# A change to a kernel

A Trainium2 kernel in raw Bass. Each change is traced through the code before it is run; then its result is given, and at the end why.

## The inputs

From the reference program:

~~~python
D_MODEL = 1024
BATCH = 1
SEQ = 512
DEPTH = 1
DEC_BATCH = 1
DEC_SEQ = 1024
PAST_LEN = 128
HEAD_DIM = 64
N_HEADS = D_MODEL // HEAD_DIM
A_HEADS = N_HEADS // 2
A_KV_HEADS = 2
A_GROUP = A_HEADS // A_KV_HEADS
A_RADIUS = 128
B_HEADS = N_HEADS - A_HEADS
B_DILATIONS = ((128, 1), (512, 4), (2048, 16))
A_WIDTH = A_HEADS * HEAD_DIM
A_KV_WIDTH = A_KV_HEADS * HEAD_DIM
B_WIDTH = B_HEADS * HEAD_DIM
MIX_WIDTH = A_WIDTH + B_WIDTH
IN_WIDTH = A_WIDTH + 2 * A_KV_WIDTH + 3 * B_WIDTH
N_EXPERTS = 16
N_GROUPS = 4
EXPERTS_PER_GROUP = N_EXPERTS // N_GROUPS
TOP_K = 2
D_EXPERT = 256
D_SHARED = 256
DEEPNORM_ALPHA = (2 * DEPTH) ** 0.25
DEEPNORM_BETA = (8 * DEPTH) ** -0.25
LN_EPS = 1e-5
RMS_EPS = 1e-6
kernel_name = "hybrid_bidir_window_dilated_moe_encoder"
_drawn_inputs = setup_inputs
def setup_inputs(seed: int = 0) -> dict:
    key = jax.random.key(seed)
    ks = jax.random.split(key, 22)
    nrm = jax.random.normal
    f32 = jnp.float32
    col_scale = jnp.concatenate([
        jnp.ones((A_WIDTH + A_KV_WIDTH,), f32),
        jnp.full((A_KV_WIDTH,), DEEPNORM_BETA, f32),
        jnp.ones((2 * B_WIDTH,), f32),
        jnp.full((B_WIDTH,), DEEPNORM_BETA, f32)])
    return {
        "x_prompt": nrm(ks[0], (BATCH, SEQ, D_MODEL), f32),
        "x_sample": nrm(ks[1], (DEC_BATCH, DEC_SEQ, D_MODEL), f32),
        "w_in": nrm(ks[2], (DEPTH, D_MODEL, IN_WIDTH), f32) * D_MODEL ** -0.5 * col_scale,
        "sink_a": nrm(ks[3], (DEPTH, A_HEADS), f32),
        "norm_a": 1.0 + 0.02 * nrm(ks[4], (DEPTH, A_WIDTH), f32),
        "norm_b": 1.0 + 0.02 * nrm(ks[5], (DEPTH, B_WIDTH), f32),
        "w_out": nrm(ks[6], (DEPTH, MIX_WIDTH, D_MODEL), f32) * MIX_WIDTH ** -0.5 * DEEPNORM_BETA,
        "ln1_g": 1.0 + 0.02 * nrm(ks[7], (DEPTH, D_MODEL), f32),
        "ln1_b": 0.02 * nrm(ks[8], (DEPTH, D_MODEL), f32),
        "w_router": nrm(ks[9], (D_MODEL, N_EXPERTS), f32) * D_MODEL ** -0.5,
        "router_bias": 0.01 * nrm(ks[10], (N_EXPERTS,), f32),
        "w_gate": nrm(ks[11], (DEPTH, N_EXPERTS, D_MODEL, D_EXPERT), f32) * D_MODEL ** -0.5,
        "w_up": nrm(ks[12], (DEPTH, N_EXPERTS, D_MODEL, D_EXPERT), f32) * D_MODEL ** -0.5,
        "w_down": nrm(ks[13], (DEPTH, N_EXPERTS, D_EXPERT, D_MODEL), f32) * D_EXPERT ** -0.5 * DEEPNORM_BETA,
        "ws_gate": nrm(ks[14], (DEPTH, D_MODEL, D_SHARED), f32) * D_MODEL ** -0.5,
        "ws_up": nrm(ks[15], (DEPTH, D_MODEL, D_SHARED), f32) * D_MODEL ** -0.5,
        "ws_down": nrm(ks[16], (DEPTH, D_SHARED, D_MODEL), f32) * D_SHARED ** -0.5 * DEEPNORM_BETA,
        "ln2_g": 1.0 + 0.02 * nrm(ks[17], (DEPTH, D_MODEL), f32),
        "ln2_b": 0.02 * nrm(ks[18], (DEPTH, D_MODEL), f32),
    }
def setup_inputs(seed=0):
    import zlib
    import numpy as np
    out = dict(_drawn_inputs(seed))
    spreads = {}
    factors = {}
    for name, (base, spread) in spreads.items():
        noise = np.random.default_rng([zlib.crc32(name.encode()), seed]).standard_normal(out[name].shape)
        drawn = base * np.exp(spread * noise) if base else spread * noise
        out[name] = __import__('jax').numpy.asarray(drawn.astype(out[name].dtype))
    for name, factor in factors.items():
        out[name] = (out[name] * factor).astype(out[name].dtype)
    return out
~~~

## The kernel

This version passes the check below. Parts that the changes do not touch are left out, as marked.

~~~python
import numpy as np
import concourse.bass as bass
from concourse import mybir
from contextlib import ExitStack
FP32 = mybir.dt.float32
FP32R = mybir.dt.float32r
I32 = mybir.dt.int32
U32 = mybir.dt.uint32
ALU = mybir.AluOpType
ACT = mybir.ActivationFunctionType
AX = mybir.AxisListType
P = 128
D = 1024
KD = D // P
SEQS = ((0, 512), (512, 1024))
TOKENS = 1536
TILES = TOKENS // P
# ... lines 18 to 28 left out
ST = 256
EARLY = 3
LATE = TOKENS // ST - EARLY
RT = 224
R1 = RT - P
SLOT_TILES = (2 * TOKENS + NE * (RT - 1)) // RT // 2 * 2 + 2
MIN_PAIRS = -(-2 * TOKENS // RT) // 2
# ... lines 36 to 42 left out
GT = 512
# ... lines 44 to 86 left out
def encoder_layer(nc, x, w_in, sink, norm_a, norm_b, w_out, ln1_g, ln1_b, w_router, router_bias,
                  w_gate, w_up, w_down, ws_gate, ws_up, ws_down, ln2_g, ln2_b,
                  tab_a, tab_1, tab_2, const, out):
    vb_d = nc.dram_tensor("vb_scratch", (TOKENS, 512), FP32, kind="Internal").ap()
    vb1_d = nc.dram_tensor("vb1_scratch", (TOKENS, 512), FP32, kind="Internal").ap()
# ... lines 92 to 97 stand in the diff
        def isb(name, *shape):
            return ctx.enter_context(nc.sbuf_tensor(name, list(shape), I32))
# ... lines 100 to 114 left out
        keep = ctx.enter_context(nc.sbuf_tensor("keep", [P, 1089], FP32))
        take, _ = cut(keep)
# ... lines 117 to 140 left out
        def split_pair(stack, name, words):
            return [stack.enter_context(nc.sbuf_tensor(name + part, [P, words], FP32R))
# ... lines 143 to 145 left out
        def plain(a):
            return a.bitcast(FP32)
        GU = KD * 2 * DE
        with ExitStack() as phase:
# ... lines 150 to 159 left out
            with ExitStack() as part:
                wv_hi, wv_lo = split_pair(part, "w_v", KD * 640)
                a_work = part.enter_context(nc.sbuf_tensor("a_work", [P, 3 * D + KD * 640 + D], FP32))
                take, _ = cut(a_work)
# ... lines 164 to 173 left out
            tB_t = phase.enter_context(nc.sbuf_tensor("tB", [P, 2 * 256 + 2 * 384], FP32))
# ... lines 175 to 180 left out
            take, _ = cut(tB_t)
            t1 = take(2, 256)
            t2 = take(2, 384)
            b_work = phase.enter_context(nc.sbuf_tensor("b_work", [P, 7088], FP32))
            take, _ = cut(b_work)
# ... lines 186 to 189 left out
            ost = [take(4, 2, OW) for _ in range(3)]
            zeros = take(256)
        with ExitStack() as phase:
            w_o_t = phase.enter_context(nc.sbuf_tensor("w_o", [P, 2 * KD * D], FP32R))
            w_o = w_o_t[:].rearrange("p (k s n) -> p k s n", s=2, n=D)
            oT_hi, oT_lo = split_pair(phase, "oT", 2 * D)
# ... lines 196 to 202 stand in the diff
            res = take(D)
            x1T_flat = take(D)
# ... lines 205 to 224 left out
        with ExitStack() as phase:
            phase.enter_context(nc.sbuf_tensor("xg2_space", [P, 8 * D], FP32))
            xg2 = split_pair(phase, "xgT2", KD * 2 * P)
        d_work = ctx.enter_context(nc.sbuf_tensor("d_work", [P, (TILES + 4) * D], FP32))
        take, _ = cut(d_work)
        base = take(TILES, D)
        xg = take(2, D)
# ... lines 232 to 238 left out
        with ExitStack() as phase:
# ... lines 240 to 244 left out
            r_work = phase.enter_context(nc.sbuf_tensor(
                "r_work", [P, 2 * GU - 2 * THIRD * (P + 3 * COLS) - 2 * TILES], FP32))
            take, _ = cut(r_work)
# ... lines 248 to 276 left out
        xg1 = split_pair(ctx, "xgT", KD * 2 * P)
        wd_lo = ctx.enter_context(nc.sbuf_tensor("w_dn_lo", [P, 2 * D], FP32R))
        tail_t = ctx.enter_context(nc.sbuf_tensor("tail", [P, 512], FP32))
# ... lines 280 to 285 stand in the diff
        w_gu = (gu0, gu1)
        take, _ = cut(raw_gu_t)
# ... lines 288 to 294 left out
        Z_ORDER = (0, 1, 2, 3, 4, 6, 7, 5, 8, 9, 10, 11)
        Z_BN, Z_ACT = Z_ORDER[0:1], Z_ORDER[1:]
# ... lines 297 to 304 left out
        bank = [ctx.enter_context(nc.psum_tensor(f"bank{b}", [P, 512], FP32)) for b in range(8)]
        names = """ones_ready id_loaded c_loaded x_ld0 x_ld1 xt_half xs_half xts_half xt_made xts_ready
# ... lines 307 to 312 left out
            lg_made lg_ready lgexp_done
            rows_ld rows1_ld base_ld acc_st acc_copied wg_ld0 wg_ld1 wd_ld wg_hi wg_lo wd_hi wd_lo xgT_made xg_hi xg_lo gx_made sg_ready
            hx_made h_hi h_lo dx_made y_read0 y_read1 y_st0 y_st1
# ... lines 316 to 322 stand in the diff
        kinds = []
# ... lines 324 to 360 left out
        BLOCKS = [(0, g) for g in range(3)] + [(k, g) for g in range(3) for k in (1, 2)]
# ... lines 362 to 389 left out
        LATE0 = EARLY + 6
        def gu_slot(s, n):
            return 1 if n < EARLY else 0 if n >= LATE0 else 1 - s
        def half_rows(n, half):
            return R1 if half and EARLY <= n < LATE0 else P
        def hidden(a, n):
# ... lines 396 to 402 stand in the diff
        PROJ_BANK_LAST = PROJ_BANK
        @block.sync
        def _(sp):
# ... lines 406 to 412 left out
            def wait(sem, value):
                sp.wait_ge(S[sem], value)
                if not isinstance(value, int):
                    sp.sem_inc(S["steps_begun"], 1)
# ... lines 417 to 427 left out
            def load_qa(i, m):
                wait("wq_lo", 2 * m)
                load_w(QA0 + i * HD, QA0 + 256 + i * HD)
            def load_qb(i, m):
                wait("wq_lo", 2 * m)
                load_w(QB0 + i * P, QB0 + HD + i * P)
            def load_kb(i, m):
                wait("wq_lo", 2 * m)
# ... lines 436 to 463 left out
            def dup(n, what, g, slot, keys):
                wait("proj_ready", n + 1)
                cols = slice(GT * g, GT * g + GT)
                for half in range(2):
                    rows = slice(HD * half, HD * half + HD)
                    for part in range(2):
                        src = plain(stage[part][rows, :])
# ... lines 471 to 515 left out
            def store_o(b, i):
                kind, g = BLOCKS[b]
# ... lines 518 to 533 left out
            def pair(i, last):
# ... lines 535 to 600 left out
                if not last:
                    wait("qk_made", i * UNITS + 56)
                    dup_pair(7, i)
                store_o(7, i)
                if not last:
                    wait("qk_made", i * UNITS + 68)
                    load_qb(i + 1, 3 * i + 6)
                    wait("biased", i * UNITS + 72)
                    sp.dma_start(t1, tab_1[i + 1]).then_inc(S["t1_loaded"], 16)
                    sp.dma_start(t2, tab_2[i + 1]).then_inc(S["t2_loaded"], 16)
                if last:
                    wait("qk_made", i * UNITS + 68)
# ... lines 613 to 618 left out
            wait("o_ready", 18 * PAIRS)
# ... lines 620 to 627 left out
            def c_step(t, s, ok):
                if ok(2) and not (isinstance(t, int) and t < 2):
                    sp.wait_ge(S["merged"], t + 1)
                    sp.dma_start(odt[s], od_t[t + 2]).then_inc(od_ld[s], 16)
# ... lines 632 to 653 stand in the diff
                if q > 1:
                    sp.wait_ge(S["xgT_made"], 2)
# ... lines 656 to 661 stand in the diff
                sp.wait_ge(S[f"x1_st{h}"], 16 * (TILES // 2))
# ... lines 663 to 668 stand in the diff
            for half in range(2):
                load_raw_gu(w_gate[first], w_up[first], half)
            sp.wait_ge(S["table_ready"], 1)
            more = sp.value_load(more_i[0:1, 0:1], min_val=MIN_PAIRS - 2, max_val=SLOT_TILES // 2 - 2)
# ... lines 673 to 676 left out
            def load_gu(j):
                e = sp.value_load(ej_i[0:1, bass.ds(j, 1)], min_val=0, max_val=NE - 1)
                for half in range(2):
                    sp.wait_ge(S["wg_lo"], j * KD + (KD // 2 + KD // 2 * half))
                    load_raw_gu(w_gate[e], w_up[e], half)
            with sp.Fori(0, more * 2 + 3) as j:
                load_gu(j + 1)
                load_d(j)
            for half in range(2):
# ... lines 686 to 701 stand in the diff
            sp.dma_start(ln2b, ln2_b.partition_broadcast(P)).then_inc(S["ln2_loaded"], 16)
# ... lines 703 to 708 stand in the diff
                sp.wait_ge(S["fin_ready"], n + 1)
                sp.dma_start(out_t[t], base[:, t, :]).then_inc(S["out_st0"], 16)
            sp.wait_ge(S["out_st0"], 16 * TILES)
        @block.tensor
        def _(pe):
            def transposes(src, banks, sem, rows=P):
# ... lines 715 to 737 left out
            def vpart(t, k, c):
                s = t % 2
                o, c0, c1 = ((bank[4 + s][:, 0:384], 0, 384), (bank[6 + s][:, 0:256], 384, 640))[c]
                x_hi, x_lo = (xT[:, t // 4, part, k, P * (t % 4):P * (t % 4) + P] for part in range(2))
# ... lines 742 to 792 left out
            KEYS = {0: (3, 0), 24: (4, 2), 40: (6, 2)}
            QUERIES = {0: (1, 5), 8: (2, 5), 16: (3, 5), 24: (4, 5), 40: (5, 5), 56: (6, 5)}
            def qk(u, i, last):
                kind, half, q_hi, q_lo, k, n, tab, v = kinds[u]
                if u in KEYS:
                    first, per = KEYS[u]
                    pe.wait_ge(S["dup_done"], 64 * (first + (i * 3 if u else 0)))
                if u in QUERIES:
                    first, per = QUERIES[u]
# ... lines 802 to 809 left out
            def pT(u, i, last):
                kind, half, q_hi, q_lo, k, n, tab, v = kinds[u]
# ... lines 812 to 818 left out
            def pv(u, i):
                kind, half, q_hi, q_lo, k, n, tab, v = kinds[u]
# ... lines 821 to 880 left out
            pe.wait_ge(S["o_ready"], 18 * PAIRS)
# ... lines 882 to 890 stand in the diff
                elif n > EARLY:
                    pe.wait_ge(S["g_ld"], (q - EARLY) * 32 - 16)
                elif n == 1:
                    pe.wait_ge(S["rows1_ld"], 16)
                else:
                    pe.wait_ge(S["rows_ld"], 16 * (n // 2 + 1))
                if n == EARLY + 2 and half:
                    pe.wait_ge(S["hx_made"], EARLY + 2)
                    transposes(src[:, half, :], bank[0:2], S["xgT_made"], R1)
                    return
                if n == EARLY and half:
                    pe.wait_ge(S["hx_made"], EARLY)
                    transposes(src[:, half, :], bank[0:2], S["xgT_made"], R1)
                    return
                if n == 2 and half:
                    transposes(src[:, half, :], bank[5:7], S["xgT_made"])
                    return
                if n > 0 or half:
                    pe.wait_ge(S["xg_lo"], 2 * q + half)
                else:
                    pe.wait_ge(S["oT_lo"], TILES)
                if n == EARLY and half == 0:
                    pe.wait_ge(S["table_ready"], 1)
                transposes(src[:, half, :], bank[5:7] if n == 0 else bank[2:4], S["xgT_made"],
                           half_rows(n, half))
# ... lines 916 to 929 left out
            def x1t(t, s, first=False, banks=bank[2:4]):
# ... lines 931 to 936 stand in the diff
                if not first:
# ... lines 938 to 942 left out
            def c_step(t, s, ok, n):
                op(t, s, n == 1, (lambda: dxt(rows0, 1, 0, 0)) if n == TILES - 1 else None)
                if ok(-2):
                    x1t(t - 2, s, n == 2)
                if ok(2):
                    if n == 1:
                        pe.wait_ge(S["res_done"], 1)
                    ot(t + 2, s)
                if n == TILES - 2:
                    dxt(rows0, 0, 0, 0)
                if ok(-3):
                    rt(t - 3, n == 3)
            for n in range(OP_UNITS, 2 * KD):
                op_first(n)
# ... lines 957 to 969 stand in the diff
                    pe.wait_ge(S["sg_ready"], q)
                else:
# ... lines 972 to 985 stand in the diff
                        last.then_inc(S["gx_made"], 1)
                    if after is not None:
                        after(f)
            def ddn(q, s, half, n):
# ... lines 990 to 998 left out
                for k in range(2):
                    for c in range(2):
                        a, b = s * 512 + k * 256 + half * P, k * D + 512 * c
                        last = three(bank[4 + 2 * half + c][0:rows, :], h_hi[:, a:a + rows], h_lo[:, a:a + rows],
# ... lines 1003 to 1009 stand in the diff
                    if f == 0:
                        x1t(TILES - 2, 0, banks=bank[5:7])
# ... lines 1012 to 1016 left out
                    if f == 2:
                        rt(TILES - 1)
                        dxt(src, 1, q + 1, n + 1)
                def first_routed(f):
                    if f in (1, 2):
                        dxt(src, f - 1, q + 1, n + 1)
                def first_late(f):
# ... lines 1024 to 1033 stand in the diff
                    for half in range(2):
                        dxt(src, half, q + 1, n + 1)
                    ddn(q - 1, 1 - s, 1, n - 1)
                    return
                if not last and among is None:
# ... lines 1039 to 1089 left out
            more = pe.value_load(more_i[0:1, 0:1], min_val=MIN_PAIRS - 2, max_val=SLOT_TILES // 2 - 2)
# ... lines 1091 to 1122 left out
        def _(act):
            def copy(o, i):
                return nc.scalar.activation(o, i, ACT.Copy)
# ... lines 1126 to 1195 left out
            STAGE_FREE = [("dup_q", 2), ("dup_q", 3), ("dup_q", 4), ("dup_done", 5), ("dup_done", 6),
                          ("dup_q", 5), ("dup_q", 6), ("dup_done", 7)]
            def stage_free(n, i):
                what, first = STAGE_FREE[n] if i + n else ("dup_done", 4)
# ... lines 1200 to 1262 left out
            def high(dst, at, step, banks, sem, rows=P):
# ... lines 1264 to 1266 left out
                copy(view[:, 4:8, :], banks[1][:].rearrange("p (k c) -> p k c", c=P)[:, :, 0:rows]).then_inc(sem, 1)
            def oT_high(t, s, banks=bank[5:7]):
                act.wait_ge(S["oT_made"], t + 1)
                high(oT_hi, s * D, P, banks, S["oT_hi"])
            def lg(t):
                act.wait_ge(S["lg_made"], t + 1)
                copy(logits[:, t, :], bank[4][:, 0:NE]).then_inc(S["lg_ready"], 1)
# ... lines 1274 to 1279 stand in the diff
            def xg_high(q, half, n, banks=bank[2:4]):
                act.wait_ge(S["xgT_made"], 2 * q + half + 1)
                high(xg_of(n)[0], half * P, 2 * P, banks, S["xg_hi"], half_rows(n, half))
            def c_step(t, s, ok, n=4):
                if ok(1):
                    oT_high(t + 1, 1 - s, bank[4:6] if n == 1 else bank[5:7])
                if ok(2) and n > 1:
                    merge_exp(t + 2)
                if ok(-4):
                    lg(t - 4)
                if ok(-3):
                    x1t(t - 3)
                if ok(2):
                    norm(t + 2, s, x1s[:, 1, 0:512] if n == 1 else bank[7][:])
                if n == TILES - 1:
                    xg_high(0, 0, 0, bank[5:7])
                if ok(-1) and ok(0):
                    store_x1(t - 1, 1 - s)
            def gu_high(n_k, k, w):
                nc.scalar.activation(w[0][:, bass.ds(k * 512, 512)], raw_gu.rearrange("p k f -> p (k f)")
                                     [:, bass.ds(k * 512, 512)], ACT.Copy).then_inc(S["wg_hi"], 1)
# ... lines 1301 to 1310 left out
            c_step(1, 1, lambda d: d < 3 and d >= -1, 1)
            act.wait_ge(S["wg_ld0"], 32)
            act.wait_ge(S["wg_ld1"], 32)
            act.wait_ge(S["y_zeroed"], 32)
# ... lines 1315 to 1326 stand in the diff
                    act.wait_ge(S["idm_made"], 3)
                    act.wait_ge(S["table_ready"], 1)
                act.wait_ge(S["gx_made"], q - 1)
# ... lines 1330 to 1333 left out
            def dn_split(q, n):
# ... lines 1335 to 1341 left out
                for c in range(4):
                    copy(wd_hi[:, 512 * c:512 * c + 512], flat[:, 512 * c:512 * c + 512]).then_inc(S["wd_hi"], 1)
            def y_rows(q, half):
# ... lines 1345 to 1347 left out
                if isinstance(q, int) and q == EARLY:
                    act.wait_ge(S["xgT_made"], 2 * EARLY + 4)
# ... lines 1350 to 1357 left out
            def store_early():
                for tile in range(EARLY):
                    for half in range(2):
                        act.wait_ge(S["y_read0" if half == 0 else "y_read1"], tile + 1)
                    act.dma_start(acc_two[tile], base[:, 2 * tile:2 * tile + 2, :]).then_inc(S["acc_st"], 16)
            def rows_hit(n):
# ... lines 1364 to 1370 left out
                act.drain()
# ... lines 1372 to 1379 stand in the diff
                    y_rows(q - 2, 1)
                if EARLY <= n - 1 <= LATE0:
                    dn_split(q - 1, n - 1)
                if EARLY < n + 1 <= LATE0:
# ... lines 1384 to 1392 left out
                if n == LATE0 + 1:
                    act.wait_ge(S["ln2_loaded"], 32)
                    copy(ident_r, ident)
                    copy(b_hi, ln2b).then_inc(S["b_split"], 1)
# ... lines 1397 to 1412 left out
                if n == LATE0 + 1:
                    act.wait_ge(S["wg_lo"], (q - (EARLY - 2)) * KD - KD)
# ... lines 1415 to 1419 left out
                act.wait_ge(S["gate_made"], q + 1)
# ... lines 1421 to 1427 stand in the diff
                if n == EARLY - 1:
# ... lines 1429 to 1435 stand in the diff
            def z_stats(t):
                c = slice(t, t + 1)
                act.wait_ge(S[f"rows_ld{t}"], acc_loaded(t))
                if t >= 2 * EARLY:
                    act.wait_ge(S["y_read0" if t % 2 == 0 else "y_read1"], more * 2 + (EARLY + 5 + t // 2 - EARLY))
# ... lines 1441 to 1462 left out
            more = act.value_load(more_i[0:1, 0:1], min_val=MIN_PAIRS - 2, max_val=SLOT_TILES // 2 - 2)
# ... lines 1464 to 1469 left out
            def scales(n, t):
                act.wait_ge(S["z_rstd"], Z_ORDER.index(t) + 1)
                copy_scaled = nc.scalar.activation(zdiag[:, n, :], ident, ACT.Copy, scale=rstd2[:, t:t + 1])
                copy_scaled.then_inc(S["z_scales"], 1)
            def rows_out(n, t):
                act.wait_ge(S["z_summed"], n + 1)
# ... lines 1476 to 1490 left out
        def _(dve):
# ... lines 1492 to 1498 left out
            def xt(t):
                dve.wait_ge(S["xs_hi"], t + 1)
                for c in range(2):
                    hi, lo = (xT[:, t // 4, part, 4 * c:4 * c + 4, P * (t % 4):P * (t % 4) + P] for part in range(2))
# ... lines 1503 to 1510 left out
            def proj_low(n, b, mod4):
                dve.wait_ge(S["proj_hi"], n + 1)
                lo, sums = by_place(stage[1][:], bank[b][:], mod4)
                hi, _ = by_place(stage[0][:], bank[b][:], mod4)
                V.tensor_tensor(lo, sums, plain(hi), ALU.subtract).then_inc(S["proj_ready"], 1)
            def xt_part(t, c):
                dve.wait_ge(S["xs_hi" if c else "xs_half"], t + 1)
                hi, lo = (xT[:, 0, part, 4 * c:4 * c + 4, P * t:P * t + P] for part in range(2))
# ... lines 1519 to 1551 left out
            def bias(u, i, last):
                kind, half, q_hi, q_lo, k, n, tab, v = kinds[u]
# ... lines 1554 to 1641 left out
            def merge_max(t, s, n):
# ... lines 1643 to 1649 left out
                V.tensor_tensor(mD[:, 3, :], mM[:, 0, :], nsink, ALU.subtract).then_inc(S["merge_need"], 1)
# ... lines 1651 to 1662 left out
            def merge_rows(t, s, parts=(0, 1, 2, 3)):
# ... lines 1664 to 1671 left out
                    V.tensor_tensor(om_of(t, s)[:, 0:512].rearrange("p (h e) -> p h e", e=HD), heads(s)[:, 0, :, 0:HD],
                                    mW[:, 0, :].unsqueeze(2).to_broadcast([P, 8, HD]), ALU.mult)
# ... lines 1674 to 1679 stand in the diff
                low(lo, hi, half * P, 2 * P, banks, S["xg_lo"], half_rows(n, half))
            def c_step(t, s, m, ok, n=4):
                if ok(-1):
                    residual(t - 1, 1 - s, (m + s) * 16, bank[6:8] if n == 1 else bank[0:2])
                if ok(2) and n > 1:
                    merge_max(t + 2, s, m * 16 + 32)
                if ok(1):
                    oT_low(t + 1, 1 - s, bank[4:6] if n == 1 else bank[5:7])
                if ok(2) and n > 1:
                    merge_factors(t + 2, s)
# ... lines 1690 to 1695 stand in the diff
                    ln1_stats(t - 1, 1 - s)
                    ln1_apply(t - 1, 1 - s, None if isinstance(t, int) and t < 3 else (m + s - 1) * 16)
# ... lines 1698 to 1703 left out
            merge_max(3, 1, 32)
            merge_factors(3, 1)
# ... lines 1706 to 1715 stand in the diff
                w_hi, w_lo = w_gu[gu_slot(s, n)]
                for k in part:
                    w = slice(512 * k, 512 * k + 512)
                    dve.wait_ge(S["wg_hi"], (q - (EARLY - 1)) * KD + (k + 1))
                    V.tensor_tensor(w_lo[:, w], flat[:, w], plain(w_hi[:, w]), ALU.subtract)\
                     .then_inc(S["wg_lo"], 1)
# ... lines 1722 to 1740 left out
            def gated(q, s, n):
                dve.wait_ge(S["sg_ready"], q + 1)
                dve.wait_ge(S["gx_made"], q + 1)
                V.tensor_tensor(hidden(hx[:, s, :], n), hidden(sg[:, s, :], n), hidden(bank[1][:], n), ALU.mult)\
                 .then_inc(S["hx_made"], 1)
            def h_low(q, s, n):
                dve.wait_ge(S["h_hi"], q + 1)
                V.tensor_tensor(hidden(h_lo[:, s * 512:s * 512 + 512], n), hidden(hx[:, s, :], n),
# ... lines 1749 to 1755 stand in the diff
                    dn_split(q - 1, n - 1)
                if EARLY < n + 1 <= LATE0:
# ... lines 1758 to 1761 left out
                if n == LATE0 + 1:
                    dve.wait_ge(S["b_split"], 1)
# ... lines 1764 to 1781 stand in the diff
            def ranks(val, tmp, rk, start):
                n = val.shape[1] * val.shape[2] // 4
# ... lines 1784 to 1916 left out
            def z_moments(t):
                dve.wait_ge(S[f"rows_ld{t}"], acc_loaded(t))
                for c in range(2):
                    V.bn_stats(zbst[:, c, :], base[:, t, 512 * c:512 * c + 512])
                dve.drain()
                V.bn_aggr(zmv[:, t, :], zbst.rearrange("p a b -> p (a b)")).then_inc(S["z_bn"], 1)
                dve.drain()
            def z_out(t):
# ... lines 1925 to 1930 left out
                else:
                    V.scalar_tensor_tensor(zb, base[:, t, :], minus_mean[:, t:t + 1], ln2g, ALU.add, ALU.mult)
                dve.drain()
                V.scalar_tensor_tensor(base[:, t, :], zb, rstd2[:, t:t + 1], ln2b, ALU.mult, ALU.add)\
                 .then_inc(S["fin_ready"], 1)
            xg_low(0, 1, 0, bank[5:7])
# ... lines 1937 to 1944 stand in the diff
            gated(0, 0, 0)
            route_groups()
# ... lines 1947 to 1971 left out
            more = dve.value_load(more_i[0:1, 0:1], min_val=MIN_PAIRS - 2, max_val=SLOT_TILES // 2 - 2)
# ... lines 1973 to 1982 left out
            def z_centre(t):
                dve.wait_ge(S["z_var"], Z_ACT.index(t) + 1)
                V.scalar_tensor_tensor(base[:, t, :], base[:, t, :], minus_mean[:, t:t + 1], ln2g, ALU.add, ALU.mult)\
                 .then_inc(S["z_centred"], 1)
# ... lines 1987 to 1993 left out
        def _(pool):
# ... lines 1995 to 1999 left out
            def c_step(t, s, ok, k=None):
                if ok(2):
                    pool.wait_ge(S["squares"], t + 3)
                    rsqrt(rms[:, s, :], ssq[:, s, :], eps_rms).then_inc(S["rms_rstd"], 1)
                if ok(-1):
                    pool.wait_ge(S["ln_var"], t)
                    rsqrt(rstd[:, 1 - s, :], mv[:, 1 - s, 1:2], eps_ln).then_inc(S["ln_rstd"], 1)
                if k is not None:
                    pool.wait_ge(S["wg_hi"], k + 1)
                    w = bass.ds(k * 512, 512)
                    G.tensor_tensor(gu1[1][:, w], raw_gu.rearrange("p k f -> p (k f)")[:, w],
                                    plain(gu1[0][:, w]), ALU.subtract).then_inc(S["wg_lo"], 1)
# ... lines 2012 to 2032 left out
            for k in range(KD):
                pool.wait_ge(S["wo_lo"], 2 * k + 2)
                for part, rows in enumerate((wo_s[k % WO_SLOTS], wo_raw[k % WO_SLOTS])):
                    pool.dma_start(wo_d[:, (2 * k + part) * D:(2 * k + part + 1) * D], rows).then_inc(S["wo_st"], 16)
# ... lines 2037 to 2039 left out
            for i in range(PAIRS):
                for g in range(3):
                    if i == PAIRS - 1 and g == 2:
                        c_step(-2, 0, lambda d: d == 2)
# ... lines 2044 to 2054 stand in the diff
                pool.wait_ge(S["xgT_made"], 2 * EARLY)
                pool.wait_ge(S["id_ready"], 1)
                for n, (place, sems) in enumerate(((xg, ("g_first", "g_ld")), (slab, ("g_second", "g_second")))):
# ... lines 2058 to 2062 left out
            def gather(q):
                pool.wait_ge(S["xgT_made"], 2 * EARLY + 2 if isinstance(q, int) and q == EARLY + 2 else q * 2)
                G.tensor_copy(idc[:], idtab[:, bass.ds((q - EARLY) * 2, 2)]).then_inc(S["ids_col"], 1)
                pool.wait_ge(S["ids_col"], q - (EARLY + 1))
                pool.sem_inc(S["gathers_begun"], 1)
                for h in range(2):
                    rows = half_rows(EARLY, h)
                    G.indirect_dma_start(out=xg[0:rows, h, :], out_offset=None, in_=x1_d,
                                         in_offset=bass.IndirectOffsetOnAxis(ap=idc[0:rows, h:h + 1].bitcast(U32),
                                                                             axis=0)).then_inc(S["g_ld"], 16)
# ... lines 2073 to 2075 left out
            def add_to_tokens(q):
# ... lines 2077 to 2085 left out
                for half in range(2):
                    pool.wait_ge(S["y_read0" if half == 0 else "y_read1"], q + 1)
                    pool.sem_inc(S["stores_begun"], 1)
# ... lines 2089 to 2101 left out
            more = pool.value_load(more_i[0:1, 0:1], min_val=MIN_PAIRS - 2, max_val=SLOT_TILES // 2 - 2)
# ... lines 2103 to 2144 left out
~~~

## The check

Each version is built for the chip and then run in the instruction-level simulator with its race detector on. The run must end, and the outputs must be finite and agree with the reference within bounds. A version can fail by a data race, a semaphore race, a deadlock, NaN or inf, wrong values, a read of memory that it has not written, or a refusal by the build. The simulator fills memory that was never written with NaN and refuses most reads of bytes that still belong to an earlier tile.

## Change 1, to the kernel above

~~~diff
--- before.py
+++ after.py
@@ -92,6 +92,7 @@
     o_d = nc.dram_tensor("o_scratch", (TOKENS, 3 * PAIRS * 2 * OW), FP32, kind="Internal").ap()
     x1_d = nc.dram_tensor("x1_scratch", (TOKENS, D), FP32, kind="Internal").ap()
     acc_d = nc.dram_tensor("acc_scratch", (TOKENS + 2 * P, D), FP32, kind="Internal").ap()
+    t_d = nc.dram_tensor("t_scratch", (LATE, 2, P, 2 * D), FP32, kind="Internal").ap()
     wo_d = nc.dram_tensor("wo_scratch", (P, 2 * KD * D), FP32, kind="Internal").ap()
     ctx = ExitStack()
     with ctx:
@@ -196,7 +197,7 @@
             xr_t = phase.enter_context(nc.sbuf_tensor("xr", [P, 2 * D], FP32))
             xr = xr_t[:].rearrange("p (s n) -> p s n", s=2)
             phase.enter_context(nc.sbuf_tensor("raw_d_space", [P, 2 * D], FP32))
-            phase.enter_context(nc.sbuf_tensor("Q4_space", [P, 2 * GT], FP32))
+            late_lo = phase.enter_context(nc.sbuf_tensor("late_lo", [P, D], FP32))
             c_work = phase.enter_context(nc.sbuf_tensor("c_work", [P, 13824], FP32))
             take, move = cut(c_work)
             x1s = take(2, D)
@@ -280,6 +281,10 @@
         raw_gu_t = ctx.enter_context(nc.sbuf_tensor("raw_gu", [P, GU], FP32))
         raw_gu = raw_gu_t[:].rearrange("p (k f) -> p k f", f=2 * DE)
         rows0 = raw_gu_t[:, 0:2 * D].rearrange("p (h d) -> p h d", d=D)
+        def late_parts(t):
+            hi = raw_gu_t[:, 3 * D:4 * D] if t in (TILES - 3, TILES - 1) else raw_gu_t[:, 2 * D:3 * D]
+            lo = base[:, 2 * EARLY, :] if t in (TILES - 3, TILES - 1) else late_lo[:]
+            return hi, lo
         with ExitStack() as phase:
             xg3 = split_pair(phase, "xgT3", KD * 2 * P)
         gu1 = split_pair(ctx, "w_gu1", GU)
@@ -316,7 +321,7 @@
             cum_need cum_made cum_read rq_ready ej_ready oneA_made id_need idm_made id_ready table_ready ids_col dst_col
             gathers_begun stores_begun g_first g_second g_ld late_ld
             gcol_ready ln2_loaded z_var z_bn z_eps z_rstd fin_ready out_st0
-            gate_made b_split b_ready z_centred z_scales z_summed fin_act""".split()
+            t_hi t_lo t_st gate_made b_split b_ready z_centred z_scales z_summed fin_act""".split()
         names += [f"rows_ld{t}" for t in range(TILES)]
         S = {n: ctx.enter_context(nc.semaphore(n)) for n in names}
         block = ctx.enter_context(nc.Block())
@@ -396,7 +401,7 @@
             rows = RT if EARLY <= n < LATE0 else ST
             return a.rearrange("p (f c) -> p f c", c=ST)[:, :, 0:rows]
         def xg_of(n):
-            return xg2 if n in (1, EARLY + 1) else xg3 if n == LATE0 + 1 else xg1
+            return xg2 if n in (1, EARLY + 1, LATE0) else xg3 if n == LATE0 + 1 else xg1
         FIRST_BANK = [4, 6, 7, 6, 7, 6]
         QK_BEHIND = 5
         PROJ_BANK = [7, 7, 6, 7, 6, 7, 6, 7, 6]
@@ -632,22 +637,30 @@
                 if ok(1):
                     sp.wait_ge(S["res_done"], t)
                     sp.dma_start(xr[:, 1 - s, :], x_t[t + 1]).then_inc(xr_ld[1 - s], 16)
+                if isinstance(t, int) and 2 * EARLY + 3 <= t < TILES - 1:
+                    store_late(t - 3)
+            def store_late(t):
+                n = t - 2 * EARLY
+                sp.wait_ge(S["t_lo"], n + 1)
+                for part, rows in enumerate(late_parts(t)):
+                    sp.dma_start(t_d[n // 2, part, :, D * (n % 2):D * (n % 2) + D], rows).then_inc(S["t_st"], 16)
             for c in range(3):
                 sp.wait_ge(o_st[c], 16 * 3 * PAIRS + 16)
             for half in range(2):
                 load_raw_gu(ws_gate, ws_up, half)
             load_raw_d(ws_down)
             c_step(1, 1, lambda d: True)
-            with sp.Fori(0, TILES // 2 - 2) as i:
+            with sp.Fori(0, TILES // 2 - 3) as i:
                 for s in range(2):
                     c_step(2 * i + 2 + s, s, lambda d: True)
-            for t in range(TILES - 2, TILES):
+            for t in range(TILES - 4, TILES):
                 c_step(t, t % 2, lambda d, t=t: 0 <= t + d < TILES)
             x1_two = x1_d.rearrange("(q h p) d -> q p h d", h=2, p=P)
             for q in range(EARLY):
                 for h in range(2):
                     sp.wait_ge(S[f"x1_st{h}"], 16 * (q + 1))
                 if q == 1:
+                    store_late(TILES - 4)
                     sp.wait_ge(S["op_made"], TILES)
                     sp.dma_start(xg, x1_two[q]).then_inc(S["rows1_ld"], 16)
                     continue
@@ -656,6 +669,7 @@
                 if q == 0:
                     sp.wait_ge(S["wg_lo"], KD)
                 sp.dma_start(slab[:] if q else rows0, x1_two[q]).then_inc(S["rows_ld"], 16)
+            store_late(TILES - 3)
             for q in range(EARLY):
                 sp.dma_start(base[:, 2 * q:2 * q + 2, :], x1_two[q]).then_inc(S["base_ld"], 16)
             for h in range(2):
@@ -663,6 +677,9 @@
             late = slice(EARLY * ST, TOKENS)
             sp.dma_start(acc_d[late].rearrange("(p a) d -> p (a d)", p=P),
                          x1_d[late].rearrange("(p a) d -> p (a d)", p=P)).then_inc(S["acc_copied"], 16)
+            store_late(TILES - 2)
+            store_late(TILES - 1)
+            sp.wait_ge(S["t_st"], 32 * 2 * LATE)
             sp.wait_ge(S["ej_ready"], 1)
             sp.wait_ge(S["wg_lo"], KD)
             first = sp.value_load(ej_i[0:1, 0:1], min_val=0, max_val=NE - 1)
@@ -686,16 +703,15 @@
                 wait("wg_lo", (more * 2 + 4) * KD + (KD // 2 + KD // 2 * half))
                 load_raw_gu(ws_gate, ws_up, half)
             def load_late(n):
-                wait("xgT_made", (more * 2 + (EARLY + 4 + n)) * 2)
-                for h in range(2):
-                    sp.dma_start(xg[:, h, :], x1_d[ST * (EARLY + n) + P * h:ST * (EARLY + n) + P * h + P, :])\
-                      .then_inc(S["late_ld"], 16)
+                for part in range(2):
+                    sp.dma_start(plain(xg_of(LATE0 + n)[part][:]), t_d[n, part]).then_inc(S["late_ld"], 16)
+            sp.wait_ge(S["gx_made"], EARLY + 2)
             load_late(0)
             load_d(more * 2 + 3)
-            load_late(1)
             wait("wd_lo", more * 8 + 20)
             load_raw_d(ws_down)
-            for n in range(2, LATE):
+            wait("gx_made", more * 2 + (EARLY + 4))
+            for n in range(1, LATE):
                 load_late(n)
             wait("wg_lo", (more * 2 + 6) * KD)
             sp.dma_start(ln2g, ln2_g.partition_broadcast(P)).then_inc(S["ln2_loaded"], 16)
@@ -703,6 +719,7 @@
             for half in range(2):
                 wait("y_st0" if half == 0 else "y_st1", more * 32 + 64)
             acc_t = acc_d.rearrange("(t p) d -> t p d", p=P)
+            wait("gx_made", more * 2 + (EARLY + 5))
             for t in Z_ORDER:
                 sp.dma_start(base[:, t, :], acc_t[t]).then_inc(S[f"rows_ld{t}"], 16)
             for n, t in enumerate(Z_DVE):
@@ -882,9 +899,7 @@
             pe.wait_ge(S["pT_ready"], UNITS * PAIRS)
             pe.wait_ge(S["wr_loaded"], 64)
             def dxt(src, half, q, n):
-                if n >= LATE0:
-                    pe.wait_ge(S["late_ld"], 32 * (n - LATE0 + 1))
-                elif n == EARLY:
+                if n == EARLY:
                     pe.wait_ge(S["g_ld" if half else "g_first"], 16)
                 elif n == EARLY + 1:
                     pe.wait_ge(S["g_second"], 32)
@@ -931,6 +946,8 @@
                 pe.wait_ge(S["x1_ready"], t + 1)
                 if not first:
                     pe.wait_ge(S["x1T_ready"], t)
+                if isinstance(t, int) and t > 2 * EARLY:
+                    pe.wait_ge(S["t_lo"], t - 2 * EARLY)
                 transposes(x1s[:, s, :], banks, S["x1T_made"])
             def rt(t, first=False):
                 pe.wait_ge(S["x1T_ready"], t + 1)
@@ -957,13 +974,16 @@
             ot(2, 0, bank[4:6])
             for t in range(1, 4):
                 c_step(t, t % 2, lambda d, t=t: 0 <= t + d < TILES, t)
-            with pe.Fori(0, TILES // 2 - 3) as i:
+            with pe.Fori(0, TILES // 2 - 4) as i:
                 for s in range(2):
                     c_step(2 * i + 4 + s, s, lambda d: True, 4)
-            for t in range(TILES - 2, TILES):
+            for t in range(TILES - 4, TILES):
                 c_step(t, t % 2, lambda d, t=t: 0 <= t + d < TILES, t)
             def dgu(q, s, n, after=None):
-                pe.wait_ge(S["xg_lo"], 2 * q + 2)
+                if n >= LATE0:
+                    pe.wait_ge(S["late_ld"], 32 * (n - LATE0 + 1))
+                else:
+                    pe.wait_ge(S["xg_lo"], 2 * q + 2)
                 if n == 0 or EARLY <= n <= LATE0:
                     pe.wait_ge(S["wg_lo"], KD if n == 0 else (q - (EARLY - 2)) * KD)
                 if n > 0:
@@ -972,14 +992,19 @@
                     pe.wait_ge(S["res_done"], TILES)
                 w_hi, w_lo = (whole(w, 2 * DE) for w in w_gu[gu_slot(s, n)])
                 x_hi, x_lo = (whole(w, 2 * P) for w in xg_of(n))
+                if n >= LATE0:
+                    x_hi, x_lo = (w[:].rearrange("p (h k c) -> p k h c", h=2, k=KD) for w in xg_of(n))
                 for f in range(4):
                     if f == 2 and n > 0:
                         pe.wait_ge(S["hx_made"], q)
                     rows = RT if EARLY <= n < LATE0 else ST
                     o = bank[f // 2][:, ST * (f % 2):ST * (f % 2) + rows]
+                    if n >= LATE0:
+                        o = o.rearrange("p (h c) -> p h c", c=P)
                     for k in range(KD):
+                        x = (x_hi[:, k], x_lo[:, k]) if n >= LATE0 else (x_hi[:, k, 0:rows], x_lo[:, k, 0:rows])
                         last = three(o, w_hi[:, k, P * f:P * f + P], w_lo[:, k, P * f:P * f + P],
-                                     x_hi[:, k, 0:rows], x_lo[:, k, 0:rows], k == 0, k == KD - 1)
+                                     x[0], x[1], k == 0, k == KD - 1)
                     if f == 1:
                         last.then_inc(S["gate_made"], 1)
                     if f == 3:
@@ -1003,7 +1028,7 @@
                                      wd_hi[:, b:b + 512], wd_lo[:, b:b + 512], k == 0, k == 1)
                 last.then_inc(S["dx_made"], 1)
             def d_step(q, s, n):
-                last = n == LATE0 + LATE - 1
+                last = n >= LATE0 - 1
                 src = slab if n == EARLY else xg
                 down = n > 0 and n != EARLY
                 def first(f):
@@ -1024,10 +1049,9 @@
                     if f == 1:
                         for half in range(2):
                             ddn(q - 1, 1 - s, half, n - 1)
-                            dxt(src, half, q + 1, n + 1)
-                among = {0: first, EARLY: first_routed, LATE0: first_late, LATE0 + 1: first_routed}.get(n)
+                among = {0: first, EARLY: first_routed, LATE0: first_late}.get(n)
                 dgu(q, s, n, among)
-                if among is not None and n != LATE0 + 1:
+                if among is not None:
                     return
                 if n == EARLY + 1:
                     ddn(q - 1, 1 - s, 0, n - 1)
@@ -1274,6 +1298,23 @@
             def x1t(t, banks=bank[2:4]):
                 act.wait_ge(S["x1T_made"], t + 1)
                 two_banks(x1T, banks, S["x1T_ready"])
+                if isinstance(t, int) and t >= 2 * EARLY:
+                    late_high(t, banks)
+            def late_high(t, banks):
+                n = t - 2 * EARLY
+                if n == 0:
+                    act.wait_ge(S["wg_lo"], KD - 2)
+                elif t == TILES - 3:
+                    act.wait_ge(S["wg_lo"], KD)
+                elif t == TILES - 2:
+                    act.wait_ge(S["t_st"], 32 * (n - 1))
+                elif t == TILES - 1:
+                    act.wait_ge(S["t_st"], 32 * (n - 1))
+                else:
+                    act.wait_ge(S["t_st"], 32 * n)
+                hi, _ = late_parts(t)
+                for c in range(2):
+                    copy(hi[:, 512 * c:512 * c + 512].bitcast(FP32R), banks[c][:]).then_inc(S["t_hi"], 1)
             def store_x1(t, s):
                 act.wait_ge(S["x1_ready"], t + 1)
                 act.dma_start(x1_t[t], x1s[:, s, :]).then_inc(S["x1_st1" if s else "x1_st0"], 16)
@@ -1315,12 +1356,14 @@
             for t in range(2, 4):
                 c_step(t, t % 2, lambda d, t=t: 0 <= t + d < TILES, t)
                 gu_high(0, t - 2, gu1)
-            with act.Fori(0, TILES // 2 - 3) as i:
+            with act.Fori(0, TILES // 2 - 4) as i:
                 for s in range(2):
                     c_step(2 * i + 4 + s, s, lambda d: True)
                     gu_high(0, 2 * i + 2 + s, gu1)
-            for t in range(TILES - 2, TILES):
+            for t in range(TILES - 4, TILES):
                 c_step(t, t % 2, lambda d, t=t: 0 <= t + d < TILES, t)
+                if t < TILES - 2:
+                    gu_high(0, t - 2, gu1)
             def gu_split(q, s, n):
                 act.wait_ge(S["wg_ld0"], (q - (EARLY - 2)) * 32)
                 if n == EARLY:
@@ -1372,8 +1415,9 @@
                 nc.scalar.activation(a, plain(a), ACT.Relu, scale=-1.0, bias=1.0).then_inc(S["oneA_made"], 1)
             def d_step(q, s, n):
                 last = n == LATE0 + LATE - 1
-                soon = n in (0, EARLY, LATE0, LATE0 + 1)
+                soon = n in (0, EARLY)
                 if n == EARLY - 1:
+                    act.wait_ge(S["t_st"], 32 * 2 * LATE)
                     for third in range(3):
                         rows_hit(third)
                 if EARLY <= n - 2 < LATE0 - 1:
@@ -1421,7 +1465,7 @@
                 nc.scalar.activation(hidden(sg[:, s, :], n), hidden(bank[0][:], n), ACT.Silu).then_inc(S["sg_ready"], 1)
                 if n == LATE0 + 1:
                     z_stats(2)
-                if not last and not soon and n >= EARLY:
+                if not soon and EARLY <= n < LATE0 - 1:
                     xg_high(q + 1, 0, n + 1)
                 act.wait_ge(S["hx_made"], q + 1)
                 copy(hidden(h_hi[:, s * 512:s * 512 + 512], n), hidden(hx[:, s, :], n)).then_inc(S["h_hi"], 1)
@@ -1429,7 +1473,7 @@
                     gu_split(q + 1, 1 - s, n + 1)
                     xg_high(q + 1, 0, n + 1)
                     xg_high(q + 1, 1, n + 1, bank[0:2])
-                elif not last and not soon and n >= EARLY:
+                elif not soon and EARLY <= n < LATE0 - 1:
                     xg_high(q + 1, 1, n + 1, bank[0:2] if n == EARLY + 1 else bank[2:4])
                 if EARLY <= n - 1 < LATE0 - 1:
                     y_rows(q - 1, 0)
@@ -1674,6 +1718,13 @@
                 if 3 in parts:
                     dve.drain()
                     V.tensor_tensor(om_of(t, s)[:, 512:1024], om_of(t, s)[:, 512:1024], junk2, ALU.add).then_inc(S["merged"], 1)
+            def late_low(t, banks=bank[2:4]):
+                hi, lo = late_parts(t)
+                for c in range(2):
+                    dve.wait_ge(S["t_hi"], 2 * (t - 2 * EARLY) + c + 1)
+                    last = V.tensor_tensor(lo[:, 512 * c:512 * c + 512].bitcast(FP32R), banks[c][:],
+                                           hi[:, 512 * c:512 * c + 512], ALU.subtract)
+                last.then_inc(S["t_lo"], 1)
             def xg_low(q, half, n, banks=bank[2:4]):
                 dve.wait_ge(S["xg_hi"], 2 * q + half + 1)
                 hi, lo = xg_of(n)
@@ -1690,6 +1741,8 @@
                     merge_rows(t + 2, s)
                 if n == TILES - 1:
                     xg_low(0, 0, 0, bank[5:7])
+                if isinstance(t, int) and t >= 2 * EARLY + 3:
+                    late_low(t - 3)
                 if n == 1:
                     dve.wait_ge(S["ln1_loaded"], 32)
                 if ok(-1):
@@ -1706,10 +1759,10 @@
             merge_rows(3, 1)
             for t in range(1, 4):
                 c_step(t, t % 2, t // 2, lambda d, t=t: 0 <= t + d < TILES, t)
-            with dve.Fori(0, TILES // 2 - 3) as i:
+            with dve.Fori(0, TILES // 2 - 4) as i:
                 for s in range(2):
                     c_step(2 * i + 4 + s, s, i + 2, lambda d: True)
-            for t in range(TILES - 2, TILES):
+            for t in range(TILES - 4, TILES):
                 c_step(t, t % 2, t // 2, lambda d, t=t: 0 <= t + d < TILES, t)
             def gu_split(q, s, n, part=range(KD)):
                 flat = raw_gu.rearrange("p k f -> p (k f)")
@@ -1749,7 +1802,8 @@
                                 hidden(plain(h_hi[:, s * 512:s * 512 + 512]), n), ALU.subtract).then_inc(S["h_lo"], 1)
             def d_step(q, s, n):
                 last = n == LATE0 + LATE - 1
-                soon = n in (0, EARLY, LATE0, LATE0 + 1)
+                soon = n in (0, EARLY)
+                rows = not soon and n < LATE0 - 1
                 if n > LATE0 + 1:
                     add_shared(q - 2, EARLY + n - 2 - LATE0, 1)
                 if EARLY <= n - 1 <= LATE0:
@@ -1764,18 +1818,17 @@
                     V.tensor_tensor(b_lo, ln2b, plain(b_hi), ALU.subtract).then_inc(S["b_ready"], 1)
                 if soon:
                     xg_low(q + 1, 0, n + 1)
-                    if n == LATE0 + 1:
-                        z_moments(Z_BN[0])
                     xg_low(q + 1, 1, n + 1)
                 if n == LATE0 + 1:
+                    z_moments(Z_BN[0])
                     z_out(0)
                 gated(q, s, n)
                 if n == LATE0 + 1:
                     z_out(1)
-                if not last and not soon:
+                if rows:
                     xg_low(q + 1, 0, n + 1)
                 h_low(q, s, n)
-                if not last and not soon:
+                if rows:
                     xg_low(q + 1, 1, n + 1, bank[0:2] if n == EARLY + 1 else bank[2:4])
                 if n > LATE0:
                     add_shared(q - 1, EARLY + n - 1 - LATE0, 0)
@@ -1937,8 +1990,11 @@
             residual(TILES - 1, 1, 16 * (TILES // 2))
             ln1_stats(TILES - 1, 1)
             ln1_apply(TILES - 1, 1, 16 * (TILES // 2 - 1))
+            late_low(TILES - 3)
             dve.drain()
             dn_split(0, 0)
+            late_low(TILES - 2, bank[5:7])
+            late_low(TILES - 1, bank[5:7])
             xg_low(1, 0, 1)
             xg_low(1, 1, 1)
             route_scores()
@@ -2044,11 +2100,11 @@
                     place_queries(i, g, i == PAIRS - 1)
             for t in range(-1, 4):
                 c_step(t, t % 2, lambda d, t=t: 0 <= t + d < TILES, t - 2 if t >= 2 else None)
-            with pool.Fori(0, TILES // 2 - 3) as i:
+            with pool.Fori(0, TILES // 2 - 4) as i:
                 for s in range(2):
                     c_step(2 * i + 4 + s, s, lambda d: True, 2 * i + 2 + s)
-            for t in range(TILES - 2, TILES + 1):
-                c_step(t, t % 2, lambda d, t=t: 0 <= t + d < TILES)
+            for t in range(TILES - 4, TILES + 1):
+                c_step(t, t % 2, lambda d, t=t: 0 <= t + d < TILES, t - 2 if t < TILES - 2 else None)
             for h in range(2):
                 pool.wait_ge(S[f"x1_st{h}"], 16 * (TILES // 2))
             def first_gathers():
~~~

### Trace

1. The diff, hunk by hunk.
- `t_d` is new: DRAM (3, 2, 128, 2048), since LATE = 3.
- `Q4_space` (1024 words) becomes `late_lo` (1024 words).
- `late_parts(t)` maps t 9, 11 to `raw_gu[3D:4D]` and `base[:, 6]`, and t 6, 7, 8, 10 to `raw_gu[2D:3D]` and `late_lo`.
- Semaphores `t_hi`, `t_lo`, `t_st` are new.
- `xg_of(9)` becomes `xg2`.
- SP: `store_late`, loop trips 3 with t 8..11 peeled, stores of 8, 9, 10, 11, a total wait on `t_st`, and `load_late` now from `t_d` under `late_ld`. A `gx_made` wait is added before the final `base` loads.
- PE: `dxt` loses the late branch, `x1t` gains a `t_lo` wait, trips become 2, and `dgu` waits on `late_ld` and uses a (k, h, c) view. Late transposes are removed.
- ACT: `late_high`, trips 2, gu_high 6 and 7 peeled, a `t_st` wait at n = 2, fewer `xg_high` calls.
- DVE: `late_low`, trips 2, fewer `xg_low` calls, `z_moments` moved.
- Pool: trips 2, k 6 and 7 peeled.

2. Peeled loops. SP runs t 2..7 in 3 trips, then 8..11. PE, ACT, DVE and Pool run 4..7 in 2 trips, then 8..11 (Pool to 12). ACT splits k = 0, 1 before, 2..5 in the loop, and 6, 7 at t = 8, 9. Pool does the same through `t - 2 if t < TILES - 2`. `wg_lo` still reaches 8. In the DVE calls, m = t//2 equals the old i + 2. No tile is lost or repeated.

3. Does `late_high(6)` overwrite raw weights still being read? It runs in ACT `c_step(9)` and writes k = 4, 5 of `raw_gu`. It waits `wg_lo` >= 6, so Pool has finished k = 5, and ACT passed gu_high 5 at t = 7. Tile 9 writes k = 6, 7 behind `wg_lo` >= 8. `rows0` is k 0..3, disjoint from both.

4. PSUM banks 2 and 3 for tile 7. ACT copies bank c and increments `t_hi`; DVE waits `2 * (t - 2 * EARLY) + c + 1`, so it reads bank 0 of the pair while ACT may be on the other. PE `x1t(7)` waits `t_lo` >= 1 before overwriting. Banks are therefore not shared at one time.

5. Does that new PE wait deadlock? PE `c_step(9)` needs `t_lo` 1 from DVE `c_step(9)`, whose printed predecessors need op(8) and ot(10), both from PE `c_step(8)`. At t = 11, PE's embedded `dxt(rows0, 1, 0, 0)` needs `xg_lo` 1. That comes from DVE `xg_low(0, 0, 0)`, fed by the transpose of PE `c_step(10)`. That transpose needs `rows_ld` 16, which SP issues after `store_late(7)`, and this needs `t_lo` 2 from `x1t(7)` of PE `c_step(9)`. The chain advances.

6. The `t_st` waits, in real numbers; each tile adds two DMAs of 16.
- Tile 7: ACT waits 32. `store_late(7)` needs `t_lo` 2, which follows that wait, so only tile 6's DMAs can supply 32.
- Tile 8: ACT waits 64. `store_late(8)` needs `t_lo` 3, behind this wait. It is exact too.
- Tile 9: ACT waits only `wg_lo` 8, as its slot is fresh. This branch asks nothing of store 8.
- Tile 10: ACT waits `32 * (n - 1)` = 96, meant as "stores 6, 7, 8 landed".

7. Can store 9 be in flight at that wait of 96? SP issues `store_late(TILES - 4)` at q == 1, then waits `op_made`, issues row loads with `xgT_made` >= 2, then runs `store_late(TILES - 3)`, whose only wait is `t_lo` >= 4. None of these is the completion of store 8. `t_lo` 4 comes from `late_low(9)`, whose `late_high(9)` did not wait on `t_st` either. So from value 64 four DMAs, two of tile 8 and two of tile 9, may be in flight together, and 96 can be met by any 32 of their increments. The Trainium skill's page DMA: Bandwidth & Descriptors says completion is not FIFO per issuing engine, and that two in-flight DMAs sharing one semaphore can satisfy the earlier count with the later one's increments. Being on the SP queue does not help.

8. Consequence at tile 10: `late_high(10)` rewrites `raw_gu[2D:3D]`, which store 8 may still be reading, and `late_low(10)` rewrites `late_lo`. The wait of 128 for tile 11 has a similar shape if store 10 is issued early; whether the x1 stores close that depends on ACT lines left out.

9. Late loads. `load_late(0)` puts two DMAs on `late_ld`; then `wait("gx_made", more * 2 + (EARLY + 4))` and `for n in range(1, LATE): load_late(n)` issue four more without a wait between. The first late q is 2*more + 7, so `gx_made` 2*more + 7 means only that the last routed step finished; it says nothing of `late_ld`. PE waits 32, then 64, then 96. The 64 needed for `xg3` can be filled by increments from the `xg1` load. Formerly `load_late` waited for `xgT_made` of the previous group, whose transpose had consumed the earlier load. That separating wait was removed. This is a second, fully printed instance of the fault.

10. Space reuse of the loads. `xg2` spans d_work words 8D..12D if the phase stack begins at the same address, which are base tiles 8..11. Its last routed reader is q = 4, covered by `gx_made` >= 5. The final `base` loads wait `gx_made` 2*more + 8, after dgu of the first late group. `xg3` lies where `gu1` starts, and the last routed step precedes `gx_made` 2*more + 7. `xg1` has the same guard. These buffers are free when written.

11. Layout. `t_d[n, part]` holds half h at D*h, with k*128 + c inside. The view `(h k c) -> p k h c` matches, and the output `(h c)` view gives 2 by 128 columns. ACT and DVE write through FP32R bitcasts, and DMA moves the bits. DVE reads one PSUM operand and one SBUF operand, which is legal. Every late tile, 6 to 11, is written to `t_d` before the wait of 192.

12. `raw_gu` reload: SP waits `t_st` 192, the full total of six tiles, which is unambiguous. `base[:, 6]` is first written by `late_low(9)` after `residual(11)`; the wait inside `residual` is left out.

13. Weighing. The values, layout, space and progress hold where visible. The ordering of DMA counts does not: `t_st` 96 is met first in time and `late_ld` 64 follows, each reachable by increments of different DMAs. A data race on `raw_gu[2D:3D]` is the possible effect on some schedules, while the ambiguous count exists on all. The forecast is a report of a semaphore race, first at the `t_st` wait of tile 10 or else at `late_ld`.

Verdict before the run: it fails with a semaphore race (chance of passing: 12 in 100).

### Result

The version failed with a semaphore race.

~~~text
SemaphoreRace: Activation (I-9169) waits for semaphore $234 t_st >= 96, which can be met by SP (I-740) (incremented it to 80), SP (I-741) (incremented it to 96) and also by SP (I-749) (incremented it to 112), SP (I-750) (incremented it to 128): on hardware the wait may pass after either.
~~~

## Why change 1 failed

Another version passed the same check. Against the failing version:

~~~diff
--- before.py
+++ after.py
@@ -319,9 +319,9 @@
             rows_ld rows1_ld base_ld acc_st acc_copied wg_ld0 wg_ld1 wd_ld wg_hi wg_lo wd_hi wd_lo xgT_made xg_hi xg_lo gx_made sg_ready
             hx_made h_hi h_lo dx_made y_read0 y_read1 y_st0 y_st1
             cum_need cum_made cum_read rq_ready ej_ready oneA_made id_need idm_made id_ready table_ready ids_col dst_col
-            gathers_begun stores_begun g_first g_second g_ld late_ld
+            gathers_begun stores_begun g_first g_second g_ld late_ld0 late_ld1
             gcol_ready ln2_loaded z_var z_bn z_eps z_rstd fin_ready out_st0
-            t_hi t_lo t_st gate_made b_split b_ready z_centred z_scales z_summed fin_act""".split()
+            t_hi t_lo t_st0 t_st1 gate_made b_split b_ready z_centred z_scales z_summed fin_act""".split()
         names += [f"rows_ld{t}" for t in range(TILES)]
         S = {n: ctx.enter_context(nc.semaphore(n)) for n in names}
         block = ctx.enter_context(nc.Block())
@@ -643,7 +643,8 @@
                 n = t - 2 * EARLY
                 sp.wait_ge(S["t_lo"], n + 1)
                 for part, rows in enumerate(late_parts(t)):
-                    sp.dma_start(t_d[n // 2, part, :, D * (n % 2):D * (n % 2) + D], rows).then_inc(S["t_st"], 16)
+                    sp.dma_start(t_d[n // 2, part, :, D * (n % 2):D * (n % 2) + D], rows)\
+                      .then_inc(S["t_st1" if t in (TILES - 3, TILES - 1) else "t_st0"], 16)
             for c in range(3):
                 sp.wait_ge(o_st[c], 16 * 3 * PAIRS + 16)
             for half in range(2):
@@ -679,7 +680,8 @@
                          x1_d[late].rearrange("(p a) d -> p (a d)", p=P)).then_inc(S["acc_copied"], 16)
             store_late(TILES - 2)
             store_late(TILES - 1)
-            sp.wait_ge(S["t_st"], 32 * 2 * LATE)
+            sp.wait_ge(S["t_st0"], 128)
+            sp.wait_ge(S["t_st1"], 64)
             sp.wait_ge(S["ej_ready"], 1)
             sp.wait_ge(S["wg_lo"], KD)
             first = sp.value_load(ej_i[0:1, 0:1], min_val=0, max_val=NE - 1)
@@ -704,7 +706,7 @@
                 load_raw_gu(ws_gate, ws_up, half)
             def load_late(n):
                 for part in range(2):
-                    sp.dma_start(plain(xg_of(LATE0 + n)[part][:]), t_d[n, part]).then_inc(S["late_ld"], 16)
+                    sp.dma_start(plain(xg_of(LATE0 + n)[part][:]), t_d[n, part]).then_inc(S[f"late_ld{n % 2}"], 16)
             sp.wait_ge(S["gx_made"], EARLY + 2)
             load_late(0)
             load_d(more * 2 + 3)
@@ -981,7 +983,7 @@
                 c_step(t, t % 2, lambda d, t=t: 0 <= t + d < TILES, t)
             def dgu(q, s, n, after=None):
                 if n >= LATE0:
-                    pe.wait_ge(S["late_ld"], 32 * (n - LATE0 + 1))
+                    pe.wait_ge(S[f"late_ld{(n - LATE0) % 2}"], 32 * ((n - LATE0) // 2 + 1))
                 else:
                     pe.wait_ge(S["xg_lo"], 2 * q + 2)
                 if n == 0 or EARLY <= n <= LATE0:
@@ -1306,12 +1308,10 @@
                     act.wait_ge(S["wg_lo"], KD - 2)
                 elif t == TILES - 3:
                     act.wait_ge(S["wg_lo"], KD)
-                elif t == TILES - 2:
-                    act.wait_ge(S["t_st"], 32 * (n - 1))
                 elif t == TILES - 1:
-                    act.wait_ge(S["t_st"], 32 * (n - 1))
+                    act.wait_ge(S["t_st1"], 32)
                 else:
-                    act.wait_ge(S["t_st"], 32 * n)
+                    act.wait_ge(S["t_st0"], 32 * min(n, 3))
                 hi, _ = late_parts(t)
                 for c in range(2):
                     copy(hi[:, 512 * c:512 * c + 512].bitcast(FP32R), banks[c][:]).then_inc(S["t_hi"], 1)
@@ -1417,7 +1417,8 @@
                 last = n == LATE0 + LATE - 1
                 soon = n in (0, EARLY)
                 if n == EARLY - 1:
-                    act.wait_ge(S["t_st"], 32 * 2 * LATE)
+                    act.wait_ge(S["t_st0"], 128)
+                    act.wait_ge(S["t_st1"], 64)
                     for third in range(3):
                         rows_hit(third)
                 if EARLY <= n - 2 < LATE0 - 1:
~~~

The rule comes from a skill page and the message agrees: a partial count on a semaphore shared by DMAs in flight together does not say which transfer landed.

All stores of `t_d` add to `t_st`, two DMAs of 16 per tile. Tile 10 has n = 4, so `late_high` waits `32 * (n - 1)` = 96, meant as stores 6, 7 and 8. ACT's wait for tile 8 secured 64. I-740 and I-741 (to 80 and 96) are then the two DMAs of store 8, and I-749 and I-750 (to 112 and 128) those of `store_late(TILES - 3)`, tile 9. `late_high(9)` waits only `wg_lo`, and `store_late` waits only `t_lo`, so store 9 can start with store 8 unfinished.

The repair gives tiles 9 and 11 `t_st1` and the rest `t_st0`. Tile 10 then waits `32 * min(n, 3)` = 96 on `t_st0`. Only stores 6, 7 and 8 can supply that, since store 10 needs a `t_lo` made later. This cures the ordering.

A chip could be harmed (not run): the Trainium skill's page on DMA says completion is not FIFO per issuing engine and reports stale reads from two DMAs sharing a semaphore. ACT could overwrite `raw_gu_t[:, 2 * D:3 * D]`, and DVE `late_lo`, while store 8 still reads them.

The trace in hindsight. The forecast was right. Steps 6 and 7 decided it: four DMAs possible above 64, and a wait of 96 that any two may fill.

Steps 8 and 12 leave points to left-out lines; step 10's addresses assume that stacks start at one place. The result settles the doubt about 96; it does not reach the wait of 128 or `late_ld`.

On step 9's second fault, the passing version gives load 1 its own `late_ld1`, so load 2 can no longer meet its wait. Loads 0 and 2 still share `late_ld0`. No printed SP line waits on `late_ld0` itself before load 2 starts, though `wait("wd_lo", more * 8 + 20)` stands between the two loads; that version passed the check.

To carry over. When a change lets several DMAs add to one semaphore and waits for a part of the total, list which DMAs can be in flight at that wait and check that each one the wait does not count is ordered after the wait or after the landing of those it counts; issue on one queue gives no such order.
